# A change to a kernel

A Trainium2 kernel in Tile for eight cores. Each change is traced through the code before it is run; then its result is given, and at the end why.

## The inputs

From the reference program:

~~~python
D_MODEL = 1024
BATCH = 1
SEQ = 1024
DEPTH = 2
PLE_DIM = 256
N_EVEN = (DEPTH + 1) // 2
N_ODD = DEPTH // 2
A_WIDTH = D_MODEL // 2
A_GROUPS = 4
A_GROUP_DIM = A_WIDTH // A_GROUPS
A_CHUNK = 128
B_HEADS = 4
B_HEAD_DIM = (D_MODEL // 2) // B_HEADS
B_WIDTH = B_HEADS * B_HEAD_DIM
B_CONV = 4
B_CHUNK = 64
C_HEADS = 8
C_HEAD_DIM = D_MODEL // (2 * C_HEADS)
C_VALUE_DIM = 2 * C_HEAD_DIM
Q_BLOCK = 128
D_FF = 4 * D_MODEL
EVEN_IN = 2 * A_WIDTH + 4 * B_WIDTH + 2 * B_HEADS
NORM_EPS = 1e-6
RES_SCALE = 0.5
kernel_name = 'hybrid_gmlp_gdn_diffattn_trunk'
~~~

The reference program's inputs, by name, type and shape, before any split over the cores:

~~~text
x: bfloat16 [1, 1024, 1024]
p: bfloat16 [2, 1, 1024, 256]
ln_mix_e: bfloat16 [1, 1024]
w_in_e: bfloat16 [1, 1024, 3080]
gmlp_v_gain: bfloat16 [1, 512]
gmlp_ws: bfloat16 [1, 4, 128, 128]
gmlp_bs: bfloat16 [1, 4, 128]
gdn_conv: bfloat16 [1, 4, 1536]
gdn_a_log: bfloat16 [1, 4]
gdn_dt_bias: bfloat16 [1, 4]
gdn_out_gain: bfloat16 [1, 128]
w_out_e: bfloat16 [1, 1024, 1024]
ln_mix_o: bfloat16 [1, 1024]
w_qkv_o: bfloat16 [1, 1024, 3072]
attn_q_gain: bfloat16 [1, 64]
attn_k_gain: bfloat16 [1, 64]
diff_lambda: bfloat16 [1, 4, 64]
attn_sub_gain: bfloat16 [1, 128]
w_out_o: bfloat16 [1, 1024, 1024]
ln_mlp: bfloat16 [2, 1024]
w_mlp1: bfloat16 [2, 1024, 4096]
w_mlp2: bfloat16 [2, 4096, 1024]
ln_ple: bfloat16 [2, 1024]
w_ple_gate: bfloat16 [2, 1024, 1024]
w_ple_proj: bfloat16 [2, 256, 1024]
~~~

## The kernel

This version passes the check below.

~~~python
import math
import numpy as np
import ml_dtypes
from concourse import mybir
import concourse.bass as bass
bf = mybir.dt.bfloat16
f32 = mybir.dt.float32
AF = mybir.ActivationFunctionType
OP = mybir.AluOpType
AX = mybir.AxisListType
ALL = ("core_a", "core_b", "hbm")
RG = [list(range(8))]
EPS = 1e-6
LAM_INIT = 0.8 - 0.6 * math.exp(-0.3)
DBG = None
def input_shard_spec():
    return {"p": (None, None, ALL, None)}
def _consts():
    j = np.arange(128)[:, None]
    i = np.arange(128)[None, :]
    ident = (i == j).astype(np.float32)
    incl = (j <= i).astype(np.float32)
    lv = []
    for l in (1, 2, 4, 8, 16, 32, 64):
        lv.append(((i // (2 * l) == j // (2 * l)) & ((i // l) % 2 == 1) & ((j // l) % 2 == 0)).astype(np.float32))
    qmask = np.where(i > j, -1e30, 0.0).astype(np.float32)
    cb = np.concatenate([ident, incl] + lv + [qmask], axis=1).astype(ml_dtypes.bfloat16)
    dmask = np.where(i < j, -1e30, 0.0).astype(np.float32)
    cf = np.concatenate([incl, dmask, np.ones((128, 128), np.float32)], axis=1).astype(np.float32)
    pos = np.arange(1024)
    sl = np.zeros((8, 2, 1024), np.float32)
    for h in range(8):
        s = 2.0 ** (-(h + 1))
        sl[h, 0] = s * (pos // 128 * 128)
        sl[h, 1] = s * (pos % 128)
    hm = np.ones((8, 3, 1), np.float32)
    hm[0] = 0.0
    return cb, cf, sl.astype(ml_dtypes.bfloat16), hm
def kernel(tc, ins, outs):
    from contextlib import ExitStack
    nc = tc.nc
    out = outs[0][0]
    cb_np, cf_np, sl_np, hm_np = _consts()
    cb_d = nc.inline_tensor(cb_np, "cbtab")
    cf_d = nc.inline_tensor(cf_np, "cftab")
    sl_d = nc.inline_tensor(sl_np, "sltab")
    hm_d = nc.inline_tensor(hm_np, "hmtab")
    V, S, G, PE, SY = nc.vector, nc.scalar, nc.gpsimd, nc.tensor, nc.sync
    es = ExitStack()
    sb = es.enter_context(tc.sbuf_pool(name="sb", bufs=1))
    wp = es.enter_context(tc.sbuf_pool(name="wp", bufs=12))
    cnt = [0]
    cur = [sb]
    gdn_es = ExitStack()
    def T(shape, dt=bf, name=None, bufs=None, pool=None, tag=None):
        cnt[0] += 1
        nm = name or f"t{cnt[0]}"
        return (pool or cur[0]).tile(shape, dt, name=nm, tag=tag or nm, bufs=bufs)
    psum = [None]
    def P(dt=f32, n=512, tag="b"):
        cnt[0] += 1
        return psum[0].tile([128, n], dt, name=f"ps{cnt[0]}", tag=tag, bufs={"f": 2, "d": 4}.get(tag))
    def Pd():
        return P(f32, 512, "d")
    def Pf(dt=f32, n=512):
        return P(dt, n, "f")
    def dbg(name, ap):
        if DBG is not None:
            DBG(tc, name, ap)
    pid = nc.sync.partition_id()
    x = ins["x"][0]
    xm = T([128, 1024], bf, "xm")
    xh = T([3, 1024], bf, "xh")
    SY.dma_start(out=xm[:], in_=x[bass.ds(pid * 128, 128), :])
    cb = T([128, 10 * 128], bf, "cb")
    S.dma_start(out=cb[:, 0:128], in_=cb_d[:, 0:128])
    SY.dma_start(out=xh[:], in_=x[bass.ds(((pid + 7) % 8) * 128 + 125, 3), :])
    hmsk = T([3, 1], f32, "hmsk")
    rows = T([56, 128], bf, "rows")
    S.dma_start(out=rows[48:56, :], in_=ins["ln_mix_e"].rearrange("o (k c) -> (o k) c", c=128))
    S.dma_start(out=rows[0:48, :], in_=ins["gdn_conv"][0].rearrange("j (b c) -> (j b) c", c=128))
    SY.dma_start(out=hmsk[:], in_=hm_d[bass.ds(pid, 1), :, :].rearrange("o a b -> (o a) b"))
    G_conv, G_mixe = 0, 48
    w_in = ins["w_in_e"][0].rearrange("(k p) n -> p k n", p=128)
    wba = T([128, 8, 8], bf, "wba")
    G.dma_start(out=wba[:], in_=w_in[:, :, 3072:3080])
    brow = T([1, 776], bf, "brow")
    G.dma_start(out=brow[:, 512:516], in_=ins["gdn_a_log"][:, :])
    G.dma_start(out=brow[:, 516:520], in_=ins["gdn_dt_bias"][:, :])
    cf = T([128, 384], f32, "cf")
    wst = T([128, 4, 128], bf, "wst")
    rows2 = T([48, 128], bf, "rows2")
    pm = [T([128, 256], bf, f"pm{l}") for l in range(2)]
    rl = [0]
    def rowload(ap, n):
        G.dma_start(out=rows2[rl[0]:rl[0] + n, :], in_=ap)
        rl[0] += n
        return rl[0] - n
    def const_loads():
        SY.dma_start(out=cf[:], in_=cf_d[:, :])
        SY.dma_start(out=cb[:, 128:1280], in_=cb_d[:, 128:1280])
    gi_ = {}
    def late_loads():
        G.dma_start(out=wst[:], in_=ins["gmlp_ws"][0].rearrange("g t s -> t g s"))
        G.dma_start(out=brow[:, 0:512], in_=ins["gmlp_v_gain"][:, :])
        G.dma_start(out=brow[:, 520:776], in_=ins["diff_lambda"].rearrange("o a d -> o (a d)"))
        gi_["bs"] = rowload(ins["gmlp_bs"][0], 4)
        gi_["og"] = rowload(ins["gdn_out_gain"][:, :], 1)
        gi_["mlp"] = rowload(ins["ln_mlp"].rearrange("o (k c) -> (o k) c", c=128), 16)
        gi_["ple"] = rowload(ins["ln_ple"].rearrange("o (k c) -> (o k) c", c=128), 16)
        gi_["mixo"] = rowload(ins["ln_mix_o"].rearrange("o (k c) -> (o k) c", c=128), 8)
        gi_["sg"] = rowload(ins["attn_sub_gain"][:, :], 1)
        for nm in ("q", "k"):
            gi_[nm] = rl[0]
            rl[0] += 1
            src = ins[f"attn_{nm}_gain"][:, :]
            for c in range(2):
                G.dma_start(out=rows2[gi_[nm]:gi_[nm] + 1, c * 64:c * 64 + 64], in_=src)
        for l in range(2):
            G.dma_start(out=pm[l][:], in_=ins["p"][l, 0])
    wdma = []
    gate = [None, None]
    def after(inst, prev):
        tc.add_manual_dep(inst.ins, prev.ins.name, mybir.DependencyInfo(mybir.DependencyClass.Sync, mybir.DependencyReason.DATA),
                          reason="stream pacing")
    def wload(view, kk=8, n=512):
        t = wp.tile([128, 8, 512], bf, name=f"w{cnt[0]}", tag="w")
        cnt[0] += 1
        if kk * n == 4096:
            dst = t[:].rearrange("p a b -> p (a b)").rearrange("p (k n) -> p k n", n=n)
        else:
            dst = t[:].rearrange("p a b -> p (a b)")[:, 0:kk * n].rearrange("p (k n) -> p k n", n=n)
        hk = kk // 2
        for a in range(2):
            d = SY.dma_start(out=dst[:, a * hk:(a + 1) * hk, :], in_=view[:, a * hk:(a + 1) * hk, :])
            if len(wdma) >= 3:
                after(d, wdma[-3])
            if gate[0] is not None:
                after(d, gate[0])
                gate[0], gate[1] = gate[1], None
            wdma.append(d)
        return dst
    def cols(w, c):
        return wload(w.rearrange("(k p) n -> p k n", p=128)[:, :, c * 512:(c + 1) * 512])
    wk = cols(ins["w_in_e"][0], 3)
    const_loads()
    wv = cols(ins["w_in_e"][0], 4)
    wq = cols(ins["w_in_e"][0], 2)
    wu = [cols(ins["w_in_e"][0], c) for c in (1, 0)][::-1]
    wz = cols(ins["w_in_e"][0], 5)
    wpp = [wload(ins["w_ple_proj"][0].rearrange("(k p) n -> p k n", p=128), 2, 1024)]
    wo = [cols(ins["w_out_e"][0], n) for n in range(2)]
    identb = cb[:, 0:128]
    inclb = cb[:, 128:256]
    lvm = [cb[:, 256 + l * 128:384 + l * 128] for l in range(7)]
    qmask = cb[:, 1152:1280]
    inclf = cf[:, 0:128]
    dmask = cf[:, 128:256]
    onesf = cf[:, 256:384]
    es1 = ExitStack()
    psum[0] = es1.enter_context(tc.psum_pool(name="ps", bufs=2))
    def rsq(dst, src, n, eps=EPS, scale=1.0):
        pw(dst, src, n * eps)
    pw_i = [None]
    def pw(dst, src, add):
        pn, fn = dst.shape[0], dst.shape[1]
        cnt[0] += 1
        t = sb.tile([128, 16], f32, name=f"pw{cnt[0]}", tag="pw", bufs=4)
        V.tensor_scalar_add(t[0:pn, 0:fn], src, add)
        pw_i[0] = G.tensor_tensor(out=dst, in0=t[0:pn, 0:fn], in1=mhalf[0:pn, 0:fn], op=OP.pow)
    warm = T([128, 512], bf, "warm")
    V.memset(warm[:], 0.0)
    wm_ps = Pf()
    def warmup(n):
        for _ in range(n):
            i_ = PE.matmul(wm_ps[:], lhsT=warm[:, 0:128], rhs=warm[:], start=True, stop=True)
        return i_
    warmup(5)
    mhalf = T([128, 16], f32, "mhalf")
    V.memset(mhalf[:], -0.5)
    phalf = T([128, 16], f32, "phalf")
    V.memset(phalf[:], 0.5)
    ones1 = T([1, 128], bf, "ones1")
    V.memset(ones1[:], 1.0)
    ones2 = T([2, 128], bf, "ones2")
    V.memset(ones2[:], 1.0)
    gt_ps = Pf(bf, 1024)
    PE.transpose(gt_ps[:, 0:56], rows[:, :], identb[0:56, 0:56])
    gt1 = T([128, 56], f32, "gt1")
    V.tensor_copy(gt1[:], gt_ps[:, 0:56])
    bcs = T([128, 8], f32, "bcs")
    vgain = T([128, 512], bf, "vgain")
    gt = T([128, 48], f32, "gt")
    w_i = warmup(6)
    def late_consts():
        bc_ps = Pf()
        PE.matmul(bc_ps[:], lhsT=ones1[:], rhs=brow[:, 0:512], start=True, stop=True)
        S.copy(vgain[:], bc_ps[:])
        gt2_ps = Pf(bf, 1024)
        PE.transpose(gt2_ps[:, 0:48], rows2[:, :], identb[0:48, 0:48])
        V.tensor_copy(gt[:], gt2_ps[:, 0:48])
        bl_ps = Pf()
        PE.matmul(bl_ps[:, 0:256], lhsT=ones1[:], rhs=brow[:, 520:776], start=True, stop=True)
        lpr = T([128, 2, 64], f32)
        lpv = bl_ps[:, 0:256].rearrange("p (a b d) -> p a b d", a=2, b=2)
        lpc = T([128, 2, 64], f32)
        V.tensor_copy(lpc[:], lpv[:, :, 0, :])
        V.tensor_mul(lpr[:], lpv[:, :, 1, :], lpc[:])
        lsum = T([128, 2], f32)
        V.tensor_reduce(out=lsum[:], in_=lpr[:], axis=AX.X, op=OP.add)
        lex = T([128, 2], f32)
        S.activation(lex[:], lsum[:], AF.Exp)
        V.tensor_sub(nlam[:], lex[:, 1:2], lex[:, 0:1])
        V.tensor_scalar_add(nlam[:], nlam[:], -LAM_INIT)
    junk = T([128, 1024], bf, "junk")
    ss = T([128, 1], f32)
    S.activation(junk[:], xm[:], AF.Square, accum_out=ss[:])
    rs = T([128, 1], f32)
    rsq(rs[:], ss[:], 1024)
    xn = T([128, 1024], bf, "xn")
    V.tensor_scalar(out=xn[:], in0=xm[:], scalar1=rs[:], scalar2=32.0, op0=OP.mult, op1=OP.mult)
    junkh = T([3, 1024], bf)
    ssh = T([3, 1], f32)
    sqh_i = S.activation(junkh[:], xh[:], AF.Square, accum_out=ssh[:])
    rsh = T([3, 1], f32)
    rsq(rsh[:], ssh[:], 1024)
    with tc.issue_after(pw_i[0].ins):
        late_loads()
    V.tensor_mul(rsh[:], rsh[:], hmsk[:])
    xnh = T([3, 1024], bf)
    xnh_i = V.tensor_scalar(out=xnh[:], in0=xh[:], scalar1=rsh[:], scalar2=32.0, op0=OP.mult, op1=OP.mult)
    def transT(dst, src, gain=None, n=8, tg="b"):
        hn = n // 2
        tps = [P(bf, 1024, tg) for _ in range(2)]
        for k in range(n):
            PE.transpose(tps[k // hn][:, (k % hn) * 128:(k % hn + 1) * 128], src[:, k * 128:(k + 1) * 128], identb)
        tv = [t_[:, 0:hn * 128].rearrange("p (k t) -> p k t", t=128) for t_ in tps]
        v_i = V.tensor_mul(dst[:, 0:hn], tv[0], gain[:, 0:hn].unsqueeze(2).to_broadcast([128, hn, 128]))
        for k in range(hn, n):
            s_i = S.activation(dst[:, k, :], tv[1][:, k - hn, :], AF.Copy, scale=gain[:, k:k + 1])
        return v_i, s_i
    hnT = T([128, 8, 132], bf, "hnT")
    gme = gt1[:, G_mixe:G_mixe + 8]
    hn_v, hn_s = transT(hnT[:, :, 4:132], xn, gme, tg="d")
    warmup(5)
    th = Pf(bf, 1024)
    for k in range(8):
        PE.transpose(th[:, k * 4:k * 4 + 3], xnh[:, k * 128:(k + 1) * 128], identb[0:3, 0:3])
    V.tensor_mul(hnT[:, :, 1:4], th[:, 0:32].rearrange("p (k t) -> p k t", t=4)[:, :, 0:3],
                 gme.unsqueeze(2).to_broadcast([128, 8, 3]))
    cur[0] = gdn_es.enter_context(tc.sbuf_pool(name="gdn", bufs=1))
    nlam = T([128, 1], f32, "nlam", pool=sb)
    def hh(t, h):
        return t[:, h * 128:(h + 1) * 128]
    def h4(t):
        return t[:].rearrange("p (h t) -> p h t", h=4)
    dg = T([128, 48, 128], bf, "dg")
    pT = T([128, 12, 132], bf, "pT")
    tnh = {}
    cvp = {}
    def behind(*ins):
        st_ = ExitStack()
        for i_ in ins:
            if i_ is not None:
                st_.enter_context(tc.issue_after(i_.ins))
        return st_
    def diags(c, va, sa, lead=0):
        for b4 in range(4):
            blk = c * 4 + b4
            for j in range(4):
                tap = gt1[:, j * 12 + blk:j * 12 + blk + 1]
                if j == 3 and sa is not None:
                    with behind(sa):
                        S.activation(dg[:, j * 12 + blk, :], identb, AF.Copy, scale=tap)
                else:
                    lead -= 1
                    with behind(None if lead >= 0 else va):
                        V.tensor_scalar(out=dg[:, j * 12 + blk, :], in0=identb, scalar1=tap, scalar2=None, op0=OP.mult)
    def conv(c, w, P, va=None, sa=None):
        with behind(va, sa):
            for half in range(2):
                pp = P()
                for b2 in range(2):
                    c0 = (half * 2 + b2) * 128
                    for k in range(8):
                        PE.matmul(pp[:, b2 * 131:(b2 + 1) * 131], lhsT=w[:, k, c0:c0 + 128], rhs=hnT[:, k, 1:132],
                                  start=(k == 0), stop=(k == 7))
                dst = pT[:, c * 4 + half * 2:c * 4 + half * 2 + 2, 0:131]
                src = pp[:, 0:262].rearrange("p (b t) -> p b t", t=131)
                if half == 0:
                    S.copy(dst, src)
                else:
                    V.tensor_copy(dst, src)
            cp = P()
            for b4 in range(4):
                blk = c * 4 + b4
                for j in range(4):
                    PE.matmul(hh(cp, b4), lhsT=pT[:, blk, j:j + 128], rhs=dg[:, j * 12 + blk, :], start=(j == 0), stop=(j == 3))
            th_ = T([128, 512], bf, "tanh", bufs=2)
            S.activation(th_[:], cp[:], AF.Tanh, scale=0.5)
            t = T([128, 512], bf, f"silu{c}")
            last[0] = V.scalar_tensor_tensor(out=t[:], in0=th_[:], scalar=1.0, in1=cp[:], op0=OP.add, op1=OP.mult)
        return t
    last = [None]
    def hT(src, nm, eng, P):
        tp = P(bf, 1024)
        for h in range(4):
            PE.transpose(hh(tp, h), hh(src, h), identb)
        t = T([128, 512], bf, nm)
        if eng is S:
            S.copy(t[:], tp[:, 0:512])
        else:
            last[0] = V.tensor_copy(t[:], tp[:, 0:512])
        return t
    diags(1, xnh_i, sqh_i, 8)
    ba_ps = Pf()
    for k in range(8):
        PE.matmul(ba_ps[:, 0:8], lhsT=hnT[:, k, 4:132], rhs=wba[:, k, :], start=(k == 0), stop=(k == 7))
    PE.matmul(ba_ps[:, 8:16], lhsT=ones1[:], rhs=brow[:, 512:520], start=True, stop=True)
    V.tensor_copy(bcs[:], ba_ps[:, 8:16])
    K2 = conv(1, wk, P)
    k2_i = last[0]
    KT = T([128, 512], bf, "KT")
    n2 = T([128, 8], f32, "n2")
    jk = T([128, 128], bf, "jk")
    jks = T([128, 128], bf, "jks")
    for h in range(2):
        S.activation(jks[:], hh(K2, 2 + h), AF.Square, accum_out=n2[:, 2 + h:3 + h])
        V.tensor_tensor_reduce(out=jk[:], in0=hh(K2, h), in1=hh(K2, h), scale=1.0, scalar=0.0, op0=OP.mult, op1=OP.add,
                               accum_out=n2[:, h:h + 1])
    kt_ps = [P(bf, 1024, "d"), P(bf, 1024, "d")]
    for h in range(4):
        PE.transpose(hh(kt_ps[h // 2], h % 2), hh(K2, h), identb)
    V.tensor_copy(KT[:, 0:256], kt_ps[0][:, 0:256])
    kt_i = S.copy(KT[:, 256:512], kt_ps[1][:, 0:256])
    nea = T([128, 4], f32)
    S.activation(nea[:], bcs[:, 0:4], AF.Exp)
    al = T([128, 4], f32)
    V.tensor_add(al[:], ba_ps[:, 4:8], bcs[:, 4:8])
    ab = T([128, 4], f32)
    S.activation(ab[:], al[:], AF.Abs)
    ex = T([128, 4], f32)
    S.activation(ex[:], ab[:], AF.Exp, scale=-1.0)
    ln = T([128, 4], f32)
    S.activation(ln[:], ex[:], AF.Ln, bias=1.0)
    sp = T([128, 4], f32)
    V.scalar_tensor_tensor(out=sp[:], in0=al[:], scalar=0.0, in1=ln[:], op0=OP.max, op1=OP.add)
    g = T([128, 4], f32)
    V.scalar_tensor_tensor(out=g[:], in0=sp[:], scalar=-1.0, in1=nea[:], op0=OP.mult, op1=OP.mult)
    be = T([128, 4], f32)
    S.activation(be[:], ba_ps[:, 0:4], AF.Exp, scale=-1.0)
    beta = T([128, 4], f32)
    V.tensor_scalar_add(be[:], be[:], 1.0)
    V.reciprocal(beta[:], be[:])
    gb = T([128, 4, 128], f32)
    V.tensor_copy(gb[:], g[:].unsqueeze(2).to_broadcast([128, 4, 128]))
    gc_ps = Pf()
    PE.matmul(gc_ps[:, 0:4], lhsT=inclf, rhs=g[:], start=True, stop=True)
    PE.matmul(gc_ps[:, 4:8], lhsT=onesf, rhs=g[:], start=True, stop=True)
    gc = T([128, 8], f32)
    V.tensor_copy(gc[:], gc_ps[:, 0:8])
    gr_ps = Pf()
    for h in range(4):
        PE.matmul(hh(gr_ps, h), lhsT=gb[:, h, :], rhs=inclf, start=True, stop=True)
    dd = T([128, 512], f32, "dd")
    for h in range(4):
        with behind(k2_i):
            V.scalar_tensor_tensor(out=hh(dd, h), in0=hh(gr_ps, h), scalar=gc[:, h:h + 1], in1=dmask,
                                   op0=OP.subtract, op1=OP.add)
    Et = T([128, 512], bf, "Et")
    S.activation(Et[:], dd[:], AF.Exp)
    egc = T([128, 4], f32)
    S.activation(egc[:], gc[:, 0:4], AF.Exp)
    egl = T([128, 4], f32)
    S.activation(egl[:], gc[:, 4:8], AF.Exp)
    edf = T([128, 4], f32)
    dgl = T([128, 4], f32)
    V.tensor_sub(dgl[:], gc[:, 4:8], gc[:, 0:4])
    S.activation(edf[:], dgl[:], AF.Exp)
    ci = T([128, 4], f32, "ci")
    V.tensor_scalar_add(ci[:], n2[:, 0:4], 4 * EPS)
    V.reciprocal(ci[:], ci[:])
    V.tensor_mul(ci[:], ci[:], beta[:])
    g_ps = P()
    for h in range(4):
        PE.matmul(hh(g_ps, h), lhsT=hh(KT, h), rhs=hh(KT, h), start=True, stop=True)
    vs = T([128, 4], f32)
    v0 = T([128, 4], f32)
    V.tensor_scalar(out=v0[:], in0=n2[:, 0:4], scalar1=4 * EPS, scalar2=0.25, op0=OP.add, op1=OP.mult)
    G.tensor_tensor(out=vs[:], in0=v0[:], in1=phalf[:, 0:4], op=OP.pow)
    At = T([128, 512], bf, "At")
    idb2 = identb.unsqueeze(1).to_broadcast([128, 2, 128])
    def g2(t, gi):
        return t[:, gi * 256:(gi + 1) * 256]
    def mask2(eng, l, gi):
        return eng.tensor_mul(g2(Ct[l], gi).rearrange("p (h t) -> p h t", h=2), g2(At, gi).rearrange("p (h t) -> p h t", h=2),
                       lvm[l].unsqueeze(1).to_broadcast([128, 2, 128]))
    Ct = [T([128, 512], bf, f"Ct{l}") for l in range(7)]
    X, XT = [None, None], [None, None]
    for gi in range(2):
        for h in (2 * gi, 2 * gi + 1):
            V.scalar_tensor_tensor(out=hh(At, h), in0=hh(g_ps, h), scalar=ci[:, h:h + 1], in1=hh(Et, h), op0=OP.mult, op1=OP.mult)
        mask2(V, 0, gi)
        XT[gi] = T([128, 256], bf, f"XT{gi}", bufs=2)
        xt_i = V.tensor_sub(XT[gi][:].rearrange("p (h t) -> p h t", h=2), idb2, g2(Ct[0], gi).rearrange("p (h t) -> p h t", h=2))
        c1_ps = P(bf, 1024, "d")
        for h in range(2):
            PE.transpose(hh(c1_ps, h), hh(XT[gi], h), identb)
        X[gi] = T([128, 256], bf, f"X{gi}", bufs=2)
        x_i = S.copy(X[gi][:], c1_ps[:, 0:256])
    for l in range(1, 7):
        for gi in range(2):
            ct_g = mask2(V if l < 2 else G, l, gi)
    fill = [None] * 8
    hv = hnT[:, :, 4:132]
    vg = T([128, 512], f32)
    ug = T([128, 512], f32)
    zt = T([128, 512], bf)
    zs = T([128, 512], bf)
    side = [(wu[1], k) for k in range(8)] + [(wu[0], k) for k in range(8)] + [(wz, k) for k in range(8)]
    side_ps = []
    def side_mm(last_mm):
        for _ in range(2):
            w_, k = side.pop(0)
            if k == 0:
                side_ps.append(P())
            with behind(last_mm):
                last_mm = PE.matmul(side_ps[-1][:], lhsT=hv[:, k, :], rhs=w_[:, k, :], start=(k == 0), stop=(k == 7))
        return last_mm
    last_mm = None
    for l in range(1, 7):
        fill[l] = (xt_i, x_i)
        for gi in range(2):
            y_ps = Pd()
            for h in range(2):
                with behind(last_mm if h == 0 else None):
                    PE.matmul(hh(y_ps, h), lhsT=hh(g2(Ct[l], gi), h), rhs=hh(X[gi], h), start=True, stop=True)
            Y = T([128, 256], bf, f"Y{gi}", bufs=2)
            x_i = S.activation(Y[:], y_ps[:, 0:256], AF.Copy, scale=-1.0)
            if l < 6:
                z_ps = Pd()
                for h in range(2):
                    PE.matmul(hh(z_ps, h), lhsT=identb, rhs=hh(X[gi], h), start=True, stop=False)
                    PE.matmul(hh(z_ps, h), lhsT=hh(XT[gi], h), rhs=hh(Y, h), start=False, stop=True)
            zt_ps = Pd()
            for h in range(2):
                last_mm = PE.matmul(hh(zt_ps, h), lhsT=hh(Y, h), rhs=hh(XT[gi], h), start=True, stop=True)
            last_mm = side_mm(last_mm)
            if l < 6:
                X[gi] = T([128, 256], bf, f"X{gi}", bufs=2)
                x_i = S.copy(X[gi][:], z_ps[:, 0:256])
            nXT = T([128, 256], bf, f"XT{gi}", bufs=2)
            xt_i = V.tensor_add(nXT[:], zt_ps[:, 0:256], XT[gi][:])
            XT[gi] = nXT
        if l == 3:
            with behind(xt_i):
                V.tensor_copy(vg[:], side_ps[0][:])
        if l == 5:
            with behind(xt_i):
                V.tensor_copy(ug[:], side_ps[1][:])
    def xt(h):
        return hh(XT[h // 2], h % 2)
    diags(2, hn_v, None)
    V2 = conv(2, wv, Pf, fill[1][0], fill[1][1])
    def hscale(src, sc, nm, beh):
        t = T([128, 512], bf, nm)
        for h in range(4):
            with behind(beh):
                V.tensor_scalar(out=hh(t, h), in0=hh(src, h), scalar1=sc[:, h:h + 1], scalar2=None, op0=OP.mult)
        return t
    kbe = T([128, 4], f32)
    kd = T([128, 4], f32)
    with behind(fill[1][0]):
        V.tensor_scalar_mul(kbe[:], egc[:], -1.0)
        V.tensor_mul(kd[:], ci[:], edf[:])
    Kbe = hscale(K2, kbe, "Kbe", fill[2][0])
    Kd = hscale(K2, kd, "Kd", fill[3][0])
    Vb = hscale(V2, vs, "Vb", fill[4][0])
    glI = T([128, 4, 128], bf, "glI")
    for h in range(4):
        with behind(ct_g):
            G.tensor_scalar(out=glI[:, h, :], in0=identb, scalar1=egl[:, h:h + 1], scalar2=None, op0=OP.mult)
    diags(0, hn_v, None)
    Q2 = conv(0, wq, Pf, fill[4][0], fill[4][1])
    with behind(fill[5][0], fill[5][1]):
        late_consts()
    w_ps = P()
    for h in range(4):
        with behind(last_mm if h == 0 else None):
            PE.matmul(hh(w_ps, h), lhsT=xt(h), rhs=hh(Kbe, h), start=True, stop=True)
    u_ps = Pd()
    for h in range(4):
        PE.matmul(hh(u_ps, h), lhsT=xt(h), rhs=hh(Vb, h), start=True, stop=True)
    Wn = T([128, 512], bf, "Wn")
    S.copy(Wn[:], w_ps[:])
    U = T([128, 512], bf, "U")
    V.tensor_copy(U[:], u_ps[:])
    snd = T([128, 8, 192], bf, "snd")
    m_ps = P()
    for h in range(4):
        PE.matmul(hh(m_ps, h), lhsT=identb, rhs=glI[:, h, :], start=True, stop=False)
        PE.matmul(hh(m_ps, h), lhsT=hh(Wn, h), rhs=hh(Kd, h), start=False, stop=True)
    b_ps = Pd()
    for h in range(4):
        PE.matmul(hh(b_ps, h), lhsT=hh(Kd, h), rhs=hh(U, h), start=True, stop=True)
    sv = snd[:].rearrange("p (h a) c -> p h a c", a=2)
    S.copy(sv[:, :, 0, 0:128], h4(m_ps))
    snd_s = S.copy(sv[:, :, 1, 0:128], h4(m_ps))
    snd_v = V.tensor_copy(snd[:, :, 128:192], b_ps[:].rearrange("p (s c) -> p s c", c=64))
    def a2a(dst, src):
        with tc.collective(replica_groups=RG, shared_outs=[dst], sems=1) as cc:
            (recv,) = cc.sems
            inc = cc.remote_dma_broadcast_einops(dst, src, remote_sem=recv, rearrange="R p S f -> S p R f")
            return cc.wait_inc(recv, inc, acquire=[dst])
    rcv = T([128, 8, 192], bf, "rcv")
    with behind(fill[6][0], fill[6][1]):
        S.activation(zt[:], side_ps[2][:], AF.Tanh, scale=0.5)
        V.scalar_tensor_tensor(out=zs[:], in0=zt[:], scalar=1.0, in1=side_ps[2][:], op0=OP.add, op1=OP.mult)
    recv_i = a2a(rcv[:], snd[:])
    with behind(snd_v):
        QT = hT(Q2, "QT", V, Pf)
        qt_i = last[0]
        qk_ps = Pf()
        for h in range(4):
            PE.matmul(hh(qk_ps, h), lhsT=hh(KT, h), rhs=hh(QT, h), start=True, stop=True)
        QKt = T([128, 512], bf, "QKt")
        for h in range(4):
            V.scalar_tensor_tensor(out=hh(QKt, h), in0=hh(qk_ps, h), scalar=ci[:, h:h + 1], in1=hh(Et, h), op0=OP.mult, op1=OP.mult)
    Qd = hscale(Q2, egc, "Qd", snd_v)
    pt_ps = Pd()
    for h in range(4):
        PE.matmul(hh(pt_ps, h), lhsT=hh(Qd, h), rhs=identb, start=True, stop=False)
        PE.matmul(hh(pt_ps, h), lhsT=hh(Wn, h), rhs=hh(QKt, h), start=False, stop=True)
    Pt = T([128, 512], bf, "Pt")
    S.copy(Pt[:], pt_ps[:])
    res = T([128, 8, 64], bf, "res")
    V.memset(res[:, 0, :], 0.0)
    V.tensor_copy(res[:, 1, :], rcv[:, 0, 128:192])
    chain = []
    for r in range(1, 7):
        s_ps = Pd()
        prev = rcv[:, 0, 128:192] if r == 1 else res[:, r, :]
        cmm = PE.matmul(s_ps[:, 0:64], lhsT=rcv[:, r, 0:128], rhs=prev, start=True, stop=True)
        chain.append((V.tensor_add(res[:, r + 1, :], s_ps[:, 0:64], rcv[:, r, 128:192]), cmm))
    S0 = T([128, 8, 64], bf, "S0")
    a2a(S0[:], res[:])
    e2 = T([128, 4], f32)
    with behind(chain[-1][0]):
        e2_i = V.memset(e2[:], 0.0)
        for h in range(4):
            V.tensor_tensor_reduce(out=jk[:], in0=hh(Q2, h), in1=hh(Q2, h), scale=1.0, scalar=0.0, op0=OP.mult, op1=OP.add,
                                   accum_out=n2[:, 4 + h:5 + h])
        V.tensor_scalar(out=e2[:], in0=n2[:, 4:8], scalar1=EPS * 128 * 128, scalar2=4 * EPS * EPS * 128 * 128, op0=OP.mult, op1=OP.add)
    cat = T([128, 1024], bf, "cat")
    def proj(ps, lhs, w):
        for k in range(8):
            PE.matmul(ps[:], lhsT=lhs[:, k, :], rhs=w[:, k, :], start=(k == 0), stop=(k == 7))
    st = T([128, 4, 6], f32)
    mvv = T([128, 4, 2], f32)
    rv = T([128, 4], f32)
    vn = T([128, 512], bf)
    wsT = T([128, 4, 128], bf)
    with behind(snd_v, snd_s):
        S.activation(vg[:], vg[:], AF.Gelu_apprx_tanh)
        S.activation(ug[:], ug[:], AF.Gelu_apprx_tanh)
    with behind(snd_v):
        wsp = Pf(bf, 1024)
        for q in range(4):
            PE.transpose(hh(wsp, q), wst[:, q, :], identb)
        V.tensor_mul(wsT[:], wsp[:, 0:512].rearrange("p (g t) -> p g t", g=4), inclb.unsqueeze(1).to_broadcast([128, 4, 128]))
    with behind(chain[0][0]):
        for q in range(4):
            V.bn_stats(st[:, q, :], vg[:, q * 128:(q + 1) * 128])
            V.bn_aggr(mvv[:, q, :], st[:, q, :])
    with behind(chain[1][0], chain[2][1], recv_i):
        pw(rv[:], mvv[:, :, 1], EPS)
        for q in range(4):
            V.tensor_scalar(out=hh(vn, q), in0=hh(vg, q), scalar1=mvv[:, q, 0:1], scalar2=rv[:, q:q + 1], op0=OP.subtract, op1=OP.mult)
        V.tensor_mul(vn[:], vn[:], vgain[:])
    with behind(chain[-1][0], chain[-1][1]):
        sps = Pf()
        for q in range(4):
            sps_i = PE.matmul(hh(sps, q), lhsT=wsT[:, q, :], rhs=hh(vn, q), start=True, stop=True)
        for q in range(4):
            V.scalar_tensor_tensor(out=hh(cat, q), in0=hh(sps, q), scalar=gt[:, gi_['bs'] + q:gi_['bs'] + q + 1], in1=hh(ug, q),
                                   op0=OP.add, op1=OP.mult)
    S0f = S0[:].rearrange("p (h a) c -> p h (a c)", a=2)
    o_ps = P()
    for h in range(4):
        PE.matmul(hh(o_ps, h), lhsT=hh(QKt, h), rhs=hh(U, h), start=True, stop=False)
        with behind(sps_i):
            omm = PE.matmul(hh(o_ps, h), lhsT=hh(Pt, h), rhs=S0f[:, h, :], start=False, stop=True)
    catT = T([128, 8, 128], bf, "catT", pool=sb)
    tpc = Pf(bf, 1024)
    for k in range(4):
        PE.transpose(hh(tpc, k), hh(cat, k), identb)
    S.copy(catT[:, 0:4, :], tpc[:, 0:512].rearrange("p (k t) -> p k t", t=128))
    so = T([128, 4], f32)
    og = T([128, 512], bf)
    jk3 = T([128, 128], bf)
    for h in range(4):
        S.activation(jk3[:], hh(o_ps, h), AF.Square, accum_out=so[:, h:h + 1])
    V.tensor_mul(og[:], o_ps[:], zs[:])
    V.tensor_add(so[:], so[:], e2[:])
    ro = T([128, 4], f32)
    G.tensor_tensor(out=ro[:], in0=so[:], in1=mhalf[:, 0:4], op=OP.pow)
    tpg = P(bf, 1024)
    for h in range(4):
        V.tensor_scalar(out=cat[:, 512 + h * 128:640 + h * 128], in0=hh(og, h), scalar1=ro[:, h:h + 1],
                        scalar2=math.sqrt(128.0), op0=OP.mult, op1=OP.mult)
        PE.transpose(hh(tpg, h), cat[:, 512 + h * 128:640 + h * 128], identb)
    dbg("cat", cat)
    V.tensor_scalar(out=catT[:, 4:8, :], in0=tpg[:, 0:512].rearrange("p (k t) -> p k t", t=128),
                    scalar1=gt[:, gi_['og']:gi_['og'] + 1], scalar2=0.5, op0=OP.mult, op1=OP.mult)
    gdn_es.close()
    cur[0] = es.enter_context(tc.sbuf_pool(name="late", bufs=1, reuse_waits="tile"))
    def outproj(lhs, ws, resid, l):
        h = T([128, 1024], f32, f"h_{l}", tag="h", bufs=2)
        hb = T([128, 1024], bf, "hb", bufs=2)
        for n in range(2):
            ps = P()
            proj(ps, lhs, ws[n])
            sl_ = slice(n * 512, (n + 1) * 512)
            V.tensor_add(hb[:, sl_], ps[:], resid[:, sl_])
            V.tensor_add(h[:, sl_], ps[:], resid[:, sl_])
        return h, hb
    def sumsq(h, nm):
        s_ = T([128, 1], f32, nm)
        S.activation(junk[:], h[:], AF.Square, accum_out=s_[:])
        return s_
    def mlp(h, hb, l):
        hT_ = T([128, 8, 128], bf, "hT", bufs=2)
        transT(hT_[:], hb, gt[:, gi_['mlp'] + 8 * l:gi_['mlp'] + 8 * l + 8])
        s_ = sumsq(h, f"ssm{l}")
        r2 = T([128, 1], f32, f"r2{l}")
        V.tensor_scalar(out=r2[:], in0=s_[:], scalar1=1.0 / 1024, scalar2=EPS, op0=OP.mult, op1=OP.add)
        V.reciprocal(r2[:], r2[:])
        aT = T([128, 32, 128], bf, "aT")
        for c in range(8):
            if l == 0 and c in (1, 3):
                gate[0] = qt_i if c == 1 else e2_i
            w = cols(ins["w_mlp1"][l], c)
            ps = P()
            for f in range(4):
                for k in range(8):
                    PE.matmul(ps[:, f * 128:(f + 1) * 128], lhsT=w[:, k, f * 128:(f + 1) * 128], rhs=hT_[:, k, :],
                              start=(k == 0), stop=(k == 7))
            rl_ = T([128, 512], bf, "rl", bufs=2)
            S.activation(rl_[:], ps[:], AF.Relu)
            V.tensor_mul(aT[:, c * 4:(c + 1) * 4, :].rearrange("p k t -> p (k t)"), rl_[:], rl_[:])
        h2 = T([128, 1024], f32, f"h2_{l}", tag="h", bufs=2)
        h2b = T([128, 1024], bf, "hb", bufs=2)
        w2 = ins["w_mlp2"][l].rearrange("(c k p) n -> p c k n", p=128, k=8)
        for n in range(2):
            ps = P()
            sl_ = slice(n * 512, (n + 1) * 512)
            for c in range(4):
                w = wload(w2[:, c, :, sl_])
                for k in range(8):
                    PE.matmul(ps[:], lhsT=aT[:, c * 8 + k, :], rhs=w[:, k, :], start=(c + k == 0), stop=(c * 8 + k == 31))
            V.scalar_tensor_tensor(out=h2b[:, sl_], in0=ps[:], scalar=r2[:], in1=h[:, sl_], op0=OP.mult, op1=OP.add)
            V.scalar_tensor_tensor(out=h2[:, sl_], in0=ps[:], scalar=r2[:], in1=h[:, sl_], op0=OP.mult, op1=OP.add)
        return h2, h2b
    def ple(h, hb, l):
        hT_ = T([128, 8, 128], bf, "hT", bufs=2)
        transT(hT_[:], hb, gt[:, gi_['ple'] + 8 * l:gi_['ple'] + 8 * l + 8])
        s_ = sumsq(h, f"ssp{l}")
        r = T([128, 1], f32, f"rp{l}")
        rsq(r[:], s_[:], 1024)
        V.tensor_scalar_mul(r[:], r[:], 16.0)
        h3 = T([128, 1024], f32, f"h3_{l}", tag="h", bufs=2)
        h3b = T([128, 1024], bf, "hb", bufs=2)
        for n in range(2):
            w = cols(ins["w_ple_gate"][l], n)
            ps = P()
            proj(ps, hT_, w)
            sl_ = slice(n * 512, (n + 1) * 512)
            tg = T([128, 512], bf, "tg", bufs=2)
            S.activation(tg[:], ps[:], AF.Tanh, scale=r[:])
            tm = T([128, 512], f32, "tm", bufs=2, tag="sq")
            V.scalar_tensor_tensor(out=tm[:], in0=tg[:], scalar=1.0, in1=pp_sb[l][:, sl_], op0=OP.add, op1=OP.mult)
            V.tensor_add(h3b[:, sl_], tm[:], h[:, sl_])
            V.tensor_add(h3[:, sl_], tm[:], h[:, sl_])
        return h3, h3b
    pp_sb = []
    def pproj(l):
        tp = P(bf, 1024)
        for k in range(2):
            PE.transpose(hh(tp, k), pm[l][:, k * 128:(k + 1) * 128], identb)
        pT_ = T([128, 2, 128], bf, f"pT{l}")
        V.tensor_copy(pT_[:].rearrange("p k t -> p (k t)"), tp[:, 0:256])
        w = wpp[l]
        t = T([128, 1024], bf, f"pp{l}")
        for n in range(2):
            ps = P()
            for k in range(2):
                PE.matmul(ps[:], lhsT=pT_[:, k, :], rhs=w[:, k, n * 512:(n + 1) * 512], start=(k == 0), stop=(k == 1))
            S.activation(t[:, n * 512:(n + 1) * 512], ps[:], AF.Copy, scale=0.5)
        pp_sb.append(t)
    pproj(0)
    es1.close()
    es1 = ExitStack()
    psum[0] = es1.enter_context(tc.psum_pool(name="psB", bufs=8))
    h, hb = outproj(catT, wo, xm, 0)
    h, hb = mlp(h, hb, 0)
    dbg("h2", h)
    h, hb = ple(h, hb, 0)
    dbg("h3", h)
    wpp.append(wload(ins["w_ple_proj"][1].rearrange("(k p) n -> p k n", p=128), 2, 1024))
    pproj(1)
    qk0 = T([128, 8, 256], bf, "qk0")
    qk1 = T([128, 8, 256], bf, "qk1")
    vr = T([128, 8, 128], bf, "vr")
    for t_, z0, z1 in ((qk0, 64, 128), (qk1, 0, 64)):
        G.memset(t_[z0:z1], 0.0)
        G.memset(t_[z0:z0 + 2, :, 0:128], 1.0)
        SY.dma_start(out=t_[z0:z0 + 2, :, 128:256], in_=sl_d[bass.ds(pid, 1), :, :].rearrange("o a (b t) -> (o a) b t", t=128))
    hT1 = T([128, 8, 128], bf, "hT", bufs=2)
    transT(hT1[:], hb, gt[:, gi_['mixo']:gi_['mixo'] + 8])
    s1 = sumsq(h, "ss1")
    r1 = T([128, 1], f32)
    rsq(r1[:], s1[:], 1024)
    V.tensor_scalar_mul(r1[:], r1[:], 32.0)
    r1s = T([128, 1], f32)
    V.tensor_mul(r1s[:], r1[:], r1[:])
    gq = T([128, 1], f32)
    V.tensor_scalar_mul(gq[:], gt[:, gi_['q']:gi_['q'] + 1], 64 ** -0.5)
    qsnd = T([128, 8, 384], bf, "qsnd")
    for c in (2, 3, 0, 1):
        w = cols(ins["w_qkv_o"][0], c)
        ps = P()
        proj(ps, hT1, w)
        sq = T([128, 512], f32, "sq", bufs=2)
        S.activation(sq[:], ps[:], AF.Square)
        n8 = T([128, 8], f32, "n8", bufs=2)
        V.tensor_reduce(out=n8[:], in_=sq[:].rearrange("p (s d) -> p s d", d=64), axis=AX.X, op=OP.add)
        m8 = T([128, 8], f32, "m8", bufs=2)
        V.tensor_scalar(out=m8[:], in0=n8[:], scalar1=r1s[:], scalar2=1.0 / 64, op0=OP.mult, op1=OP.mult)
        V.tensor_scalar_add(m8[:], m8[:], EPS)
        G.tensor_tensor(out=m8[:], in0=m8[:], in1=mhalf[:, 0:8], op=OP.pow)
        V.tensor_scalar(out=m8[:], in0=m8[:], scalar1=r1[:], scalar2=None, op0=OP.mult)
        qn = T([128, 512], bf, "qn", bufs=2)
        V.tensor_mul(qn[:].rearrange("p (s d) -> p s d", d=64), ps[:].rearrange("p (s d) -> p s d", d=64),
                     m8[:].unsqueeze(2).to_broadcast([128, 8, 64]))
        tp = P(bf, 1024)
        for b in range(4):
            PE.transpose(hh(tp, b), hh(qn, b), identb)
        off = 0 if c < 2 else 128
        h0 = (c % 2) * 4
        gg = gq[:] if c < 2 else gt[:, gi_['k']:gi_['k'] + 1]
        V.tensor_scalar(out=qsnd[:, h0:h0 + 4, off:off + 128], in0=tp[:, 0:512].rearrange("p (h t) -> p h t", h=4),
                        scalar1=gg, scalar2=None, op0=OP.mult)
    for c in range(2):
        w = cols(ins["w_qkv_o"][0], 4 + c)
        ps = P()
        proj(ps, hT1, w)
        S.activation(qsnd[:, c * 4:c * 4 + 4, 256:384], ps[:].rearrange("p (h t) -> p h t", h=4), AF.Copy, scale=r1[:])
    gate[0] = None
    with tc.collective(replica_groups=RG, shared_outs=[qk0[0:64], qk1[64:128], vr[:]], sems=1) as cc:
        (recv,) = cc.sems
        inc = cc.remote_dma_broadcast_einops(qk0[0:64], qsnd[0:64, :, 0:256], remote_sem=recv, rearrange="R p S f -> S p R f")
        inc += cc.remote_dma_broadcast_einops(qk1[64:128], qsnd[64:128, :, 0:256], remote_sem=recv, rearrange="R p S f -> S p R f")
        inc += cc.remote_dma_broadcast_einops(vr[:], qsnd[:, :, 256:384], remote_sem=recv, rearrange="R p S f -> S p R f")
        cc.wait_inc(recv, inc, acquire=[qk0[0:64], qk1[64:128], vr[:]])
    es1.close()
    es2 = ExitStack()
    ps2 = es2.enter_context(tc.psum_pool(name="ps2", bufs=3))
    ps3 = es2.enter_context(tc.psum_pool(name="ps3", bufs=1))
    osnd = T([128, 8, 128], bf, "osnd")
    qk = [qk0, qk1]
    for i in reversed(range(8)):
        n = (i + 1) * 128
        pr = []
        dgs = []
        for r in range(2):
            sps_ = ps2.tile([128, 1024], f32, name=f"sc{i}_{r}", tag="s")
            for b0 in range(0, i + 1, 4):
                nb = min(4, i + 1 - b0)
                cs = slice(b0 * 128, (b0 + nb) * 128)
                last = (b0 + nb == i + 1)
                smm = PE.matmul(sps_[:, cs].rearrange("p (b t) -> p b t", t=128), lhsT=qk[r][:, i, 0:128],
                                rhs=qk[r][:, b0:b0 + nb, 128:256], start=True, stop=not last)
                if gate[0] is None:
                    gate[0] = smm
                if last:
                    PE.matmul(sps_[:, i * 128:n], lhsT=identb, rhs=qmask, start=False, stop=True)
            nm = T([128, 1], f32, "nm", bufs=4)
            V.tensor_reduce(out=nm[:], in_=sps_[:, 0:n], axis=AX.X, op=OP.max, negate=True)
            p_ = T([128, 1024], bf, "p_", bufs=4)
            l_ = T([128, 1], f32, "l_", bufs=4)
            S.activation(p_[:, 0:n], sps_[:, 0:n], AF.Exp, bias=nm[:], accum_out=l_[:])
            il = T([128, 1], f32, "il", bufs=4)
            V.reciprocal(il[:], l_[:])
            d_ = T([128, 128], bf, "d_", bufs=4)
            if r == 0:
                V.tensor_scalar(out=d_[:], in0=identb, scalar1=il[:], scalar2=None, op0=OP.mult)
            else:
                V.tensor_scalar(out=d_[:], in0=identb, scalar1=il[:], scalar2=nlam[:], op0=OP.mult, op1=OP.mult)
            pr.append(p_)
            dgs.append(d_)
        at = T([128, 1024], bf, "at", bufs=2)
        for b0 in range(0, i + 1, 4):
            nb = min(4, i + 1 - b0)
            ap_ = ps3.tile([128, 512], f32, name=f"ap{i}_{b0}", tag="a")
            for b in range(nb):
                js = slice((b0 + b) * 128, (b0 + b + 1) * 128)
                PE.matmul(hh(ap_, b), lhsT=pr[0][:, js], rhs=dgs[0][:], start=True, stop=False)
                PE.matmul(hh(ap_, b), lhsT=pr[1][:, js], rhs=dgs[1][:], start=False, stop=True)
            if b0 == 0 and i >= 4:
                S.copy(at[:, b0 * 128:(b0 + nb) * 128], ap_[:, 0:nb * 128])
            else:
                V.tensor_copy(at[:, b0 * 128:(b0 + nb) * 128], ap_[:, 0:nb * 128])
        op_ = ps3.tile([128, 512], f32, name=f"op{i}", tag="o")
        for j in range(i + 1):
            PE.matmul(op_[:, 0:128], lhsT=at[:, j * 128:(j + 1) * 128], rhs=vr[:, j, :], start=(j == 0), stop=(j == i))
        jk2 = T([128, 128], f32, "jk2", bufs=2)
        s_ = T([128, 1], f32, "os", bufs=2)
        S.activation(jk2[:], op_[:, 0:128], AF.Square, accum_out=s_[:])
        r_ = T([128, 1], f32, "or", bufs=2)
        rsq(r_[:], s_[:], 128)
        V.tensor_scalar(out=osnd[:, i, :], in0=op_[:, 0:128], scalar1=r_[:], scalar2=math.sqrt(128.0), op0=OP.mult, op1=OP.mult)
    orc = T([128, 8, 128], bf, "orc")
    a2a(orc[:], osnd[:])
    es2.close()
    es3 = ExitStack()
    psum[0] = es3.enter_context(tc.psum_pool(name="ps4", bufs=8))
    oT = T([128, 8, 128], bf, "oT")
    tpo = P(bf, 1024)
    for k in range(8):
        PE.transpose(tpo[:, k * 128:(k + 1) * 128], orc[:, k, :], identb)
    V.tensor_scalar(out=oT[:], in0=tpo[:].rearrange("p (k t) -> p k t", t=128), scalar1=gt[:, gi_['sg']:gi_['sg'] + 1],
                    scalar2=1.0 - LAM_INIT, op0=OP.mult, op1=OP.mult)
    h, hb = outproj(oT, [cols(ins["w_out_o"][0], n) for n in range(2)], h, 1)
    dbg("h4", h)
    h, hb = mlp(h, hb, 1)
    dbg("h5", h)
    h, hb = ple(h, hb, 1)
    every = T([128, 2, 8, 512], bf, "every", tag="aT")
    for n in range(2):
        with tc.collective(replica_groups=RG, shared_outs=[every[:, n]], sems=1) as cc:
            (recv,) = cc.sems
            inc = cc.remote_dma_broadcast_einops(every[:, n], hb[:, n * 512:(n + 1) * 512], remote_sem=recv, repeat="R p f -> S p R f")
            cc.wait_inc(recv, inc, acquire=[every[:, n]])
        SY.dma_start(out=out.rearrange("(r p) f -> p r f", r=8)[:, :, n * 512:(n + 1) * 512], in_=every[:, n])
    es3.close()
    es.close()
~~~

## The check

Each version is built for the chip and then run in the instruction-level simulator with its race detector on. The run must end, and the outputs must be finite and agree with the reference within bounds. A version can fail by a data race, a semaphore race, a deadlock, NaN or inf, wrong values, a read of memory that it has not written, or a refusal by the build. The simulator fills memory that was never written with NaN and refuses most reads of bytes that still belong to an earlier tile. Tile gives a tile its slot at its first write; tiles of one tag take their slots in the order in which the code first writes them, while other ready work may be reordered; a deadlock over slots is found when the kernel is built. The race detector takes semaphore waits and drains, with what follows from them, as order. Queue order serves between TensorE's matmuls and transposes, except in the row-tile case below; on another engine it does not order a compute instruction's write after an earlier compute instruction's read, whatever the distance. It also counts as data races, when nothing orders them, two engines on one PSUM bank and 32-partition quadrant, reads included; two matmuls from different row tiles of one tiling mode into one bank and quadrant; and two Pool instructions in which different Q7 cores both read or both write the same 16 partitions, the cores being counted from each operand's start partition. A wait on an engine's compute instruction covers its earlier compute instructions. Most reads of SBUF or PSUM bytes last written under another tensor's name are refused, padding included.

## Change 1, to the kernel above

~~~diff
--- before.py
+++ after.py
@@ -119,7 +119,8 @@
         for l in range(2):
             G.dma_start(out=pm[l][:], in_=ins["p"][l, 0])
     wdma = []
-    gate = [None, None]
+    gate = [None]
+    gates = {}
     def after(inst, prev):
         tc.add_manual_dep(inst.ins, prev.ins.name, mybir.DependencyInfo(mybir.DependencyClass.Sync, mybir.DependencyReason.DATA),
                           reason="stream pacing")
@@ -137,7 +138,9 @@
                 after(d, wdma[-3])
             if gate[0] is not None:
                 after(d, gate[0])
-                gate[0], gate[1] = gate[1], None
+                gate[0] = None
+            if len(wdma) in gates:
+                after(d, gates[len(wdma)])
             wdma.append(d)
         return dst
     def cols(w, c):
@@ -414,50 +417,46 @@
     fill = [None] * 8
     hv = hnT[:, :, 4:132]
     vg = T([128, 512], f32)
-    ug = T([128, 512], f32)
+    ug = T([128, 512], bf)
     zt = T([128, 512], bf)
     zs = T([128, 512], bf)
-    side = [(wu[1], k) for k in range(8)] + [(wu[0], k) for k in range(8)] + [(wz, k) for k in range(8)]
-    side_ps = []
-    def side_mm(last_mm):
-        for _ in range(2):
-            w_, k = side.pop(0)
-            if k == 0:
-                side_ps.append(P())
+    def side(ps_, w_, ks, last_mm):
+        for k in ks:
             with behind(last_mm):
-                last_mm = PE.matmul(side_ps[-1][:], lhsT=hv[:, k, :], rhs=w_[:, k, :], start=(k == 0), stop=(k == 7))
+                last_mm = PE.matmul(ps_[:], lhsT=hv[:, k, :], rhs=w_[:, k, :], start=(k == 0), stop=(k == 7))
         return last_mm
+    vps = P()
     last_mm = None
     for l in range(1, 7):
         fill[l] = (xt_i, x_i)
+        Y = [None, None]
         for gi in range(2):
             y_ps = Pd()
             for h in range(2):
                 with behind(last_mm if h == 0 else None):
-                    PE.matmul(hh(y_ps, h), lhsT=hh(g2(Ct[l], gi), h), rhs=hh(X[gi], h), start=True, stop=True)
-            Y = T([128, 256], bf, f"Y{gi}", bufs=2)
-            x_i = S.activation(Y[:], y_ps[:, 0:256], AF.Copy, scale=-1.0)
+                    y_mm = PE.matmul(hh(y_ps, h), lhsT=hh(g2(Ct[l], gi), h), rhs=hh(X[gi], h), start=True, stop=True)
+            last_mm = y_mm
+            Y[gi] = T([128, 256], bf, f"Y{gi}", bufs=2)
+            x_i = S.activation(Y[gi][:], y_ps[:, 0:256], AF.Copy, scale=-1.0)
+        if l > 2:
+            last_mm = side(vps, wu[1], (2 * l - 6, 2 * l - 5), last_mm)
+        for gi in range(2):
             if l < 6:
                 z_ps = Pd()
                 for h in range(2):
-                    PE.matmul(hh(z_ps, h), lhsT=identb, rhs=hh(X[gi], h), start=True, stop=False)
-                    PE.matmul(hh(z_ps, h), lhsT=hh(XT[gi], h), rhs=hh(Y, h), start=False, stop=True)
+                    with behind(last_mm if h == 0 else None):
+                        PE.matmul(hh(z_ps, h), lhsT=identb, rhs=hh(X[gi], h), start=True, stop=False)
+                    PE.matmul(hh(z_ps, h), lhsT=hh(XT[gi], h), rhs=hh(Y[gi], h), start=False, stop=True)
+                X[gi] = T([128, 256], bf, f"X{gi}", bufs=2)
+                x_i = S.copy(X[gi][:], z_ps[:, 0:256])
             zt_ps = Pd()
             for h in range(2):
-                last_mm = PE.matmul(hh(zt_ps, h), lhsT=hh(Y, h), rhs=hh(XT[gi], h), start=True, stop=True)
-            last_mm = side_mm(last_mm)
-            if l < 6:
-                X[gi] = T([128, 256], bf, f"X{gi}", bufs=2)
-                x_i = S.copy(X[gi][:], z_ps[:, 0:256])
+                with behind(last_mm if h == 0 else None):
+                    zt_mm = PE.matmul(hh(zt_ps, h), lhsT=hh(Y[gi], h), rhs=hh(XT[gi], h), start=True, stop=True)
+            last_mm = zt_mm
             nXT = T([128, 256], bf, f"XT{gi}", bufs=2)
             xt_i = V.tensor_add(nXT[:], zt_ps[:, 0:256], XT[gi][:])
             XT[gi] = nXT
-        if l == 3:
-            with behind(xt_i):
-                V.tensor_copy(vg[:], side_ps[0][:])
-        if l == 5:
-            with behind(xt_i):
-                V.tensor_copy(ug[:], side_ps[1][:])
     def xt(h):
         return hh(XT[h // 2], h % 2)
     diags(2, hn_v, None)
@@ -502,7 +501,10 @@
         PE.matmul(hh(m_ps, h), lhsT=hh(Wn, h), rhs=hh(Kd, h), start=False, stop=True)
     b_ps = Pd()
     for h in range(4):
-        PE.matmul(hh(b_ps, h), lhsT=hh(Kd, h), rhs=hh(U, h), start=True, stop=True)
+        last_mm = PE.matmul(hh(b_ps, h), lhsT=hh(Kd, h), rhs=hh(U, h), start=True, stop=True)
+    ups, zps = Pf(), Pf()
+    last_mm = side(ups, wu[0], range(8), last_mm)
+    last_mm = side(zps, wz, range(8), last_mm)
     sv = snd[:].rearrange("p (h a) c -> p h a c", a=2)
     S.copy(sv[:, :, 0, 0:128], h4(m_ps))
     snd_s = S.copy(sv[:, :, 1, 0:128], h4(m_ps))
@@ -513,14 +515,11 @@
             inc = cc.remote_dma_broadcast_einops(dst, src, remote_sem=recv, rearrange="R p S f -> S p R f")
             return cc.wait_inc(recv, inc, acquire=[dst])
     rcv = T([128, 8, 192], bf, "rcv")
-    with behind(fill[6][0], fill[6][1]):
-        S.activation(zt[:], side_ps[2][:], AF.Tanh, scale=0.5)
-        V.scalar_tensor_tensor(out=zs[:], in0=zt[:], scalar=1.0, in1=side_ps[2][:], op0=OP.add, op1=OP.mult)
     recv_i = a2a(rcv[:], snd[:])
     with behind(snd_v):
-        QT = hT(Q2, "QT", V, Pf)
+        QT = hT(Q2, "QT", V, lambda dt, n: P(dt, n, "d"))
         qt_i = last[0]
-        qk_ps = Pf()
+        qk_ps = Pd()
         for h in range(4):
             PE.matmul(hh(qk_ps, h), lhsT=hh(KT, h), rhs=hh(QT, h), start=True, stop=True)
         QKt = T([128, 512], bf, "QKt")
@@ -540,7 +539,8 @@
     for r in range(1, 7):
         s_ps = Pd()
         prev = rcv[:, 0, 128:192] if r == 1 else res[:, r, :]
-        cmm = PE.matmul(s_ps[:, 0:64], lhsT=rcv[:, r, 0:128], rhs=prev, start=True, stop=True)
+        with behind(last_mm if r == 1 else None):
+            cmm = PE.matmul(s_ps[:, 0:64], lhsT=rcv[:, r, 0:128], rhs=prev, start=True, stop=True)
         chain.append((V.tensor_add(res[:, r + 1, :], s_ps[:, 0:64], rcv[:, r, 128:192]), cmm))
     S0 = T([128, 8, 64], bf, "S0")
     a2a(S0[:], res[:])
@@ -561,10 +561,14 @@
     vn = T([128, 512], bf)
     wsT = T([128, 4, 128], bf)
     with behind(snd_v, snd_s):
-        S.activation(vg[:], vg[:], AF.Gelu_apprx_tanh)
-        S.activation(ug[:], ug[:], AF.Gelu_apprx_tanh)
+        gl_i = S.activation(vg[:], vps[:], AF.Gelu_apprx_tanh)
+    with behind(gl_i):
+        gl_i = S.activation(ug[:], ups[:], AF.Gelu_apprx_tanh)
+    with behind(gl_i, chain[-1][0]):
+        S.activation(zt[:], zps[:], AF.Tanh, scale=0.5)
+        V.scalar_tensor_tensor(out=zs[:], in0=zt[:], scalar=1.0, in1=zps[:], op0=OP.add, op1=OP.mult)
     with behind(snd_v):
-        wsp = Pf(bf, 1024)
+        wsp = P(bf, 1024)
         for q in range(4):
             PE.transpose(hh(wsp, q), wst[:, q, :], identb)
         V.tensor_mul(wsT[:], wsp[:, 0:512].rearrange("p (g t) -> p g t", g=4), inclb.unsqueeze(1).to_broadcast([128, 4, 128]))
@@ -599,7 +603,11 @@
     og = T([128, 512], bf)
     jk3 = T([128, 128], bf)
     for h in range(4):
-        S.activation(jk3[:], hh(o_ps, h), AF.Square, accum_out=so[:, h:h + 1])
+        if h < 2:
+            S.activation(jk3[:], hh(o_ps, h), AF.Square, accum_out=so[:, h:h + 1])
+        else:
+            V.tensor_tensor_reduce(out=jk[:], in0=hh(o_ps, h), in1=hh(o_ps, h), scale=1.0, scalar=0.0, op0=OP.mult, op1=OP.add,
+                                   accum_out=so[:, h:h + 1])
     V.tensor_mul(og[:], o_ps[:], zs[:])
     V.tensor_add(so[:], so[:], e2[:])
     ro = T([128, 4], f32)
@@ -637,8 +645,9 @@
         V.reciprocal(r2[:], r2[:])
         aT = T([128, 32, 128], bf, "aT")
         for c in range(8):
-            if l == 0 and c in (1, 3):
-                gate[0] = qt_i if c == 1 else e2_i
+            if l == 0 and c == 0:
+                gates[len(wdma)] = qt_i
+                gates[len(wdma) + 3] = e2_i
             w = cols(ins["w_mlp1"][l], c)
             ps = P()
             for f in range(4):
~~~

### Trace

1. The diff, in order.
   - `gate` shrinks to one cell and a dict `gates`, keyed by `len(wdma)`, is added; `wload` waits on `gates[len(wdma)]`.
   - `ug` becomes bf16. The list `side` becomes a function, and one PSUM tile `vps` (tag "b") is opened before the doubling loop.
   - The loop is split: both `y_ps`, then side matmuls for l > 2, then `z_ps` and `zt_ps` per group (tag "d"). `Y` becomes a list. The copies to `vg` and `ug` go.
   - After `b_ps`, `ups` and `zps` (both tag "f") take 16 matmuls.
   - The early `zt`/`zs` block goes. `QT` and `qk_ps` move from tag "f" to "d".
   - The first chain matmul is put behind `last_mm`.
   - Both Gelus now read PSUM, `zt`/`zs` move after them, and `wsp` moves to tag "b".
   - The squares of `o_ps` for heads 2 and 3 move to VectorE.
   - The MLP gates become entries at `len(wdma)` and `len(wdma) + 3`.

2. Gates. At `c == 0` let N be `len(wdma)`. The halves of c = 0 are N and N+1, and those of c = 1 are N+2 and N+3. So the first half of c = 0 waits for `qt_i`, and the second half of c = 1 for `e2_i`. Can `qt_i` or `e2_i` depend on those loads? Nine weight tiles precede them (wk, wv, wq, two wu, wz, wpp, two wo), and Q2, the chain and `e2` read only those or the exchanged `rcv`. Both producers are traced before the MLP. The later `gate[0] = smm` use still works with one cell, and no `gate[1]` remains. Closed.

3. Loop, by hand. For l = 1, `last_mm` is None for the first `y_ps`, and `behind` skips None. Order is y0, y1, z0, zt0, z1, zt1: six "d" tiles on four slots. z1 needs a slot that `Y[0]`'s copy frees, and that copy needs only y0. zt1 takes the one from `Y[1]`, or z0's after the X copy. For l = 4 side issues k = 2, 3 between y1 and z0. For l = 6 there is no z, and k = 6, 7 end the group. Is the old X overwritten too early? `X[gi]` is reassigned after both y and z of that group have been traced, and its tag has two buffers; `zt_ps` reads XT and Y only. Every `behind` points backwards in the trace. No cycle.

4. `vps`: l = 3..6 gives k = 0,1 | 2,3 | 4,5 | 6,7, so start at k = 0 and stop at k = 7 each occur once, in a bank of its own. Does a start elsewhere clear its bits? The other groups have other tiles, hence other banks. Closed.

5. Tag "b" has two slots. First writes run g_ps, vps, w_ps, m_ps, wsp, o_ps, tpg. vps holds one slot until the `vg` Gelu, which follows `snd_s`. w_ps takes g_ps's slot, m_ps follows the `Wn` copy, and wsp follows the `snd` copies or the Gelu. None of those releases needs a "b" tile later than the one that takes the slot.

6. Tag "f" has two slots. After conv 2 and conv 0 come bc_ps, gt2_ps, bl_ps, ups, zps, sps, tpc. ups and zps wait for the copies in `late_consts`, which do not depend on the chain. sps needs ups to be released by `ug`'s Gelu; tpc needs zps to be released by `zs` or sps by `cat`. `zs` waits on `chain[-1][0]`, and the chain waits on the zps matmuls through `behind(last_mm ...)`. The direction is zps matmuls, chain, zs, tpc. No loop.

7. Lambda for `hT`: the call `P(bf, 1024)` passes two positional arguments, and the lambda calls the outer `P(dt, n, "d")`, which gives 2 KiB per partition, one bank. `qk_ps` is then evacuated by `QKt`, which has one PSUM input and SBUF `Et`. Legal.

8. Activations. `S.activation(vg[:], vps[:], ...)` reads fp32 PSUM and writes SBUF, and `ug` in bf16 is later only `in1` beside PSUM `sps`. `zs` reads `zt` (SBUF) and `zps` (PSUM). Each has one PSUM input. Do ScalarE and VectorE meet in zps's bank? `zs` reads `zt`, which the ScalarE read of zps produces, so that is ordered.

9. The squares. Heads 0 and 1 stay on ScalarE. For h = 2 and h = 3 the line is `V.tensor_tensor_reduce(out=jk[:], in0=hh(o_ps, h), in1=hh(o_ps, h), ...`. `o_ps = P()` is PSUM, so both tensor inputs of one VectorE instruction lie in PSUM. The Trainium skill's PSUM page states that a VectorE instruction may take at most one tensor input from PSUM, and that the chip reads a second one as zeros without reporting an error. The exempt cases are pointer scalars and the match-value pairs; this instruction is neither. The other uses of this instruction take SBUF `K2` and `Q2`. `late_consts` shows the contrast: `lpc` is copied to SBUF before `tensor_mul` reads it beside `lpv`.

10. Does the equality of the two operands rescue it? The rule counts tensor inputs, not distinct addresses, and `in0` and `in1` are separate operand streams. If the instruction did reach the chip, the product would be zero and `so[:, 2:4]` would hold only `e2`. `ro` would then be the inverse root of an epsilon term, and heads 2 and 3 would lose their normalisation. So the operand is not allowed, and carrying it out as the chip does would give wrong values as well.

11. Remaining aspects of that hunk. ScalarE and VectorE both read o_ps's bank; Tile serialises same-bank accesses of two engines within a tensor, so this is not a collision. `jk` belongs to the still open gdn pool, and its earlier writers and this one are all tracked. `so` columns 0 to 3 are all written before `tensor_add`.

12. Space: `ug` loses 1 KiB per partition and no SBUF tile is added. PSUM stays at 2 + 2 + 4 banks.

13. Weighing. Slots, gates and ordering close. The one fault is step 9, certain on every schedule: two PSUM tensor operands in one VectorE instruction. A refusal of the illegal operand at build comes first; wrong values for heads 2 and 3 are the alternative if the instruction is let through. The printed lines do not show the builder's check itself. The forecast is a refusal by the build.

Verdict before the run: the build refuses it (chance of passing: 17 in 100).

### Result

The version was refused by the build.

~~~text
AssertionError: custom_op TENSOR_TENSOR_REDUCE: in0 and in1 are both PSUM; copy one to SBUF first
~~~

## Trying a fix

Step 9 found it: `in0` and `in1` of the TENSOR_TENSOR_REDUCE are both `hh(o_ps, h)`, in PSUM, for heads 2 and 3. The repair supplies an SBUF copy `oc` and keeps these squares on VectorE. No other printed VectorE line pairs two PSUM tensors.

~~~diff
--- before.py
+++ after.py
@@ -603,9 +603,11 @@
     og = T([128, 512], bf)
     jk3 = T([128, 128], bf)
+    oc = T([128, 256], bf, "oc")
+    V.tensor_copy(oc[:], o_ps[:, 256:512])
     for h in range(4):
         if h < 2:
             S.activation(jk3[:], hh(o_ps, h), AF.Square, accum_out=so[:, h:h + 1])
         else:
-            V.tensor_tensor_reduce(out=jk[:], in0=hh(o_ps, h), in1=hh(o_ps, h), scale=1.0, scalar=0.0, op0=OP.mult, op1=OP.add,
+            V.tensor_tensor_reduce(out=jk[:], in0=hh(oc, h - 2), in1=hh(oc, h - 2), scale=1.0, scalar=0.0, op0=OP.mult, op1=OP.add,
                                    accum_out=so[:, h:h + 1])
     V.tensor_mul(og[:], o_ps[:], zs[:])
~~~

Both inputs become bf16 SBUF slices, the form that `K2` and `Q2` already use. `h - 2` selects columns 0 to 255 of `oc`, which hold heads 2 and 3. `oc` adds 512 bytes per partition against the 1 KiB saved by `ug`. Rounding before squaring shifts the norm of two heads slightly, well inside bf16 error. The main risk is a scheduling fault in the split loop or moved tags, hidden because the build stopped earlier. Chance of passing: 80 in 100.

The patched version passed the check.

The run confirms that the copy to `oc` satisfies the build and that the values stay within bounds, with `o_ps` for heads 2 and 3 rounded to bf16 before it is squared. It was a simulator run; the patched version was not run on a chip. The patch cures the fault. Besides the dependence of the squares on `oc`, its copy reads `o_ps`'s bank, and Tile puts it in order with the ScalarE squares of heads 0 and 1, which read the same bank. It keeps heads 2 and 3 on VectorE at the price of one more copy and 512 bytes per partition. The change's other hunks were not tested one by one.

## Why change 1 failed

The Trainium skill's PSUM page states the deciding rule: a VectorE instruction takes at most one tensor input from PSUM. The message applies it to this instruction and shows that two operands that name the same slice still count as two. Before the change, `S.activation` with `AF.Square` read `o_ps` as its single tensor input for all four heads. The build gives no program, so nothing reaches a chip.

The trace in hindsight. The forecast was right. Step 9 decided it, and step 10 excluded an exemption for equal operands. Step 5's list is partial: conv 1 writes three "b" tiles before `g_ps`, and `pproj(0)` writes three after `tpg` in the same pool. Step 6 speaks only of copies in `late_consts`, but the last read of `bl_ps` is the `V.tensor_mul` into `lpr`; that does not depend on the chain either. Recounted: nine weight tiles precede the MLP; six "d" tiles for l = 1; the seven "b" and seven "f" first writes that steps 5 and 6 list; 2 + 2 + 4 banks. Step 13 said that the builder's check is not printed, so refusal rather than wrong values was a likely guess there; the message settles it. Step 12's total holds for the change as traced; in the patched version `oc` takes back half of the 1 KiB. The patched version keeps the gates, the slot changes, the moved Gelus and the split of the squares, so the doubts closed in steps 2 to 8 are borne out in the simulator.

To carry over. When a square-and-sum moves from a one-input ScalarE activation to VectorE's `tensor_tensor_reduce`, check the memory of both inputs: passing one PSUM tile twice still counts as two PSUM tensor inputs. The limit of one PSUM tensor input holds for VectorE instructions in general; pointer scalars and the match-value pairs do not count.
